# A change to a kernel

A Trainium2 kernel in Tile. Each change is traced through the code before it is run; then its result is given, and at the end why.

## The inputs

From the reference program:

~~~python
D_MODEL = 1024
BATCH = 1
SEQ = 256
DEPTH = 1
HEAD_DIM = 64
N_Q_HEADS = 8
N_KV_HEADS = 2
Q_PER_KV = N_Q_HEADS // N_KV_HEADS
ATTN_WIDTH = N_Q_HEADS * HEAD_DIM
KV_WIDTH = N_KV_HEADS * HEAD_DIM
WINDOW = 128
ATTN_BLOCK = WINDOW
ROPE_THETA = 10000.0
CONV_WIDTH = D_MODEL - ATTN_WIDTH
CONV_K = 3
IN_PROJ_WIDTH = ATTN_WIDTH + 2 * KV_WIDTH + 3 * CONV_WIDTH
SPLITS = (ATTN_WIDTH, ATTN_WIDTH + KV_WIDTH, ATTN_WIDTH + 2 * KV_WIDTH,
          ATTN_WIDTH + 2 * KV_WIDTH + CONV_WIDTH, ATTN_WIDTH + 2 * KV_WIDTH + 2 * CONV_WIDTH)
PEER_HEADS = 8
PEER_KEYS = 128
PEER_EXPERTS = PEER_KEYS * PEER_KEYS
PEER_TOPK = 16
PEER_QDIM = 256
PEER_HALF = PEER_QDIM // 2
PEER_CHUNK = 128
N_MOD = 6
EPS = 1e-6
NEG = -1e30
N_META = 16
S5_WIDTH = D_MODEL // 2
S5_GROUP = 16
S5_GROUPS = S5_WIDTH // S5_GROUP
S5_STATE = 64
DT_MIN = 1e-3
DT_MAX = 1e-1
M_HEADS = 4
M_DK = D_MODEL // 8
M_DV = D_MODEL // 4
M_QK_WIDTH = M_HEADS * M_DK
M_V_WIDTH = M_HEADS * M_DV
M_CHUNK = 64
def setup_inputs(seed=0):
    out = dict(first_inputs(seed))
    for name, value in second_inputs(seed + 1).items():
        if name != "x":
            out[name + "_2"] = value
    return out
def setup_inputs(seed=0):
    import zlib
    import numpy as np
    out = dict(_drawn_inputs(seed))
    spreads = {}
    factors = {'norm1_g': 6.857,
     'q_norm_g': 8.0,
     'k_norm_g': 8.0,
     'sinks': 64.0,
     'attn_out_g': 8.0,
     'conv_out_g': 8.0,
     'norm2_g': 8.0,
     'peer_wq': 3.906,
     'peer_subkeys': 3.933,
     'peer_u': 4.337,
     'peer_v': 3.873,
     'qk_conv_b_2': 8.0,
     's5_lambda_re_2': 64.0,
     's5_lambda_im_2': 58.248,
     's5_log_dt_2': 60.952,
     's5_b_re_2': 64.0,
     's5_b_im_2': 64.0,
     's5_c_re_2': 64.0,
     's5_c_im_2': 64.0,
     'm_norm_g_2': 7.803,
     'ln1_b_2': 2.681,
     'b_up_2': 4.607,
     'ln2_b_2': 2.759}
    for name, (base, spread) in spreads.items():
        noise = np.random.default_rng([zlib.crc32(name.encode()), seed]).standard_normal(out[name].shape)
        drawn = base * np.exp(spread * noise) if base else spread * noise
        out[name] = __import__('jax').numpy.asarray(drawn.astype(out[name].dtype))
    for name, factor in factors.items():
        out[name] = (out[name] * factor).astype(out[name].dtype)
    return out
~~~

## The kernel

This version passes the check below. Parts that the changes do not touch are left out, as marked.

~~~python
from collections import deque
from contextlib import ExitStack
import concourse.bass as bass
import concourse.tile as tile
from concourse import mybir
F32 = mybir.dt.float32
F32R = mybir.dt.float32r
F16 = mybir.dt.float16
I32 = mybir.dt.int32
U32 = mybir.dt.uint32
AF = mybir.ActivationFunctionType
ALU = mybir.AluOpType
AX = mybir.AxisListType
PSUM = bass.MemoryType.PSUM
# ... lines 15 to 25 left out
HEAD_ORDER = [0, 4, 1, 5, 2, 6, 3, 7]
VEC = {}
_n = 0
for _name, _w in (
    ("ada_b", 48), ("norm1_g", 8), ("norm2_g", 8), ("attn_g", 4), ("conv_g", 4),
    ("conv_w", 12), ("ln0_g", 8), ("ln0_b", 8), ("b_u", 4), ("b_q", 4), ("b_k", 4), ("b_v", 8),
# ... lines 32 to 37 left out
NVEC = _n
ROW = {}
_n = 0
for _name, _w in (("qkg", 640), ("sinks", 8), ("mask0", 128), ("mask1", 256)):
    ROW[_name] = (_n, _w)
# ... lines 43 to 49 stand in the diff
DRAIN_AT = 4
LEAD = 2
EARLY = (127,)
QKV_LOADS = ((), (2,), (), (2, 4), (2,), (4,), (2,), ())
# ... lines 54 to 60 stand in the diff
TP = 4
LEAD_DVE = ((), (1, 3))
# ... lines 63 to 72 stand in the diff
NC = sum(n * w for _, n, w in CAND)
class K:
    def __init__(self, ctx, tc, a, out, tap=None):
        self.tc, self.nc, self.a, self.out = tc, tc.nc, a, out
        self.tap = tap or (lambda name, ap: None)
        p = lambda name, bufs=1, **kw: ctx.enter_context(tc.tile_pool(name=name, bufs=bufs, **kw))
# ... lines 79 to 96 left out
    def over(self, side, name, **kw):
        self.stacks[side].close()
        return self.stacks[side].enter_context(self.tc.tile_pool(name=name, bufs=1, side=side, **kw))
# ... lines 100 to 104 left out
    def bank(self, name="bk"):
        return self.ps.tile([128, 512], F32, tag="b", name=name, bufs=4)
# ... lines 107 to 110 left out
    def sums(self, name):
        return [[self.single(name) for _ in range(2)] for _ in range(2)]
    def pair(self, name, n):
        x = self.rr.tile([128, 16 * K1], F32R, tag="rr", name=name)
        w = n if n % 32 == 0 else K1
        x = x[:, 0:16 * w].rearrange("p (z k t) -> p z k t", z=2, k=8)
        return x[:, 0, :, 0:n], x[:, 1, :, 0:n]
# ... lines 118 to 123 left out
    def named(self, name, n, half=0):
        if name not in self.areas:
            self.areas[name] = self.area(n, half)
        return self.areas[name]
# ... lines 128 to 137 left out
    def vec(self, name, i=0, n=1):
        o, _ = VEC[name]
        return self.vecs[:, o + i:o + i + n]
    def row(self, name, i=0, n=None):
# ... lines 142 to 145 left out
    def load(self, src, name="raw", n=1024, ring=None):
        if ring:
            t = ring[0]
            ring.rotate(-1)
        else:
            t = self.load_tile(name)
        self.issue(t[:, 0:n], src)
        return t
# ... lines 154 to 170 left out
        self.last_lo = x
        return hi, lo
    def stream(self, src, n=1024, ring=None, o=0):
        return self.split_tile(self.load(src, n=n, ring=ring), n, o)
    def split_into(self, hi, lo, x, act=False):
        if act:
            self.nc.scalar.activation(out=hi, in_=x, func=AF.Copy)
        else:
            self.nc.vector.tensor_copy(out=hi, in_=x)
        return self.nc.vector.tensor_tensor(out=lo, in0=x, in1=hi.bitcast(F32), op=ALU.subtract)
    def mm3(self, out, w, x, first, last, before=None):
        mm = self.nc.tensor.matmul
        i = mm(out, lhsT=w[0], rhs=x[0], start=first, stop=False)
        if before is not None:
            self.after(i, before)
        mm(out, lhsT=w[0], rhs=x[1], start=False, stop=False)
        return mm(out, lhsT=w[1], rhs=x[0], start=False, stop=last)
    def after(self, x, y):
        self.tc.add_manual_dep(x.ins, y.ins.name, mybir.DependencyInfo(
            mybir.DependencyClass.NoSync, mybir.DependencyReason.DATA), reason="order")
# ... lines 191 to 203 left out
    def rms_scale(self, ssq, n, width, eps):
        v = self.work(20, "rs_v", 3)[:, 0:n]
        self.nc.vector.tensor_scalar(
            out=v, in0=ssq, scalar1=1.0 / width, scalar2=eps, op0=ALU.mult, op1=ALU.add
        )
        return self.rsqrt(v)
# ... lines 210 to 218 left out
    def transposed(self, xn, k):
        if k % 2 == 0:
            self.tp = self.bank("tp")
        b = self.tp[:, (k % 2) * 256:(k % 2) * 256 + 256]
        for t in range(2):
            self.nc.tensor.transpose(
                b[:, t * 128:t * 128 + 128], xn[:, t, k * 128:k * 128 + 128], self.ident
            )
        return b
    def lead_in(self, xn, scale, bias, hi, lo, f, tiles, m=0):
        nc = self.nc
        w = [x.rearrange("p (k f) -> p k f", k=8) for x in tiles]
        banks = [self.single("lead") for _ in w]
        for t in range(2):
            o = m + 128 * t
            c = slice(o if t else 0, o + 128)
            for k in range(8):
                if k % TP == 0:
                    tp = self.bank("tp")
                    for i in range(TP):
                        nc.tensor.transpose(
                            tp[:, i * 128:i * 128 + 128], xn[:, t, (k + i) * 128:(k + i) * 128 + 128], self.ident
                        )
                b = tp[:, (k % TP) * 128:(k % TP) * 128 + 128]
                y, z, u = f[:, k, o:o + 128], scale[:, k:k + 1], bias[:, k:k + 1]
                if k % 4 in LEAD_DVE[t]:
                    nc.vector.tensor_scalar(out=y, in0=b, scalar1=z, scalar2=u, op0=ALU.mult, op1=ALU.add)
                else:
                    x = nc.scalar.activation(out=y, in_=b, func=AF.Identity, scale=z, bias=u)
# ... lines 248 to 251 left out
        c = slice(m, m + 256)
        for k in range(8):
            x = self.split_into(hi[:, k, c], lo[:, k, c], f[:, k, c])
# ... lines 255 to 257 left out
    def setup(self):
# ... lines 259 to 264 left out
        self.x1 = self.area(2048, 1).rearrange("p (t d) -> p t d", t=2)
# ... lines 266 to 270 left out
        nc.sync.dma_start(out=self.x1, in_=a["x"].rearrange("(t p) d -> p t d", p=128))
# ... lines 272 to 275 left out
    def silu_row(self, row):
        nc = self.nc
        nc.sync.dma_start(out=row, in_=self.a["c"].to_broadcast([128, 1024]))
        nc.scalar.activation(out=row, in_=row, func=AF.Silu)
        self.c_row = row
    def silu_row_at_once(self, row):
        nc, b = self.nc, self.wide("c_row")
        nc.sync.dma_start(out=row[0:1], in_=self.a["c"])
        for h in range(2):
            nc.tensor.matmul(
                b[:, h, :], lhsT=self.ones[0:1, :], rhs=row[0:1, 512 * h:512 * h + 512], start=True, stop=True
# ... lines 287 to 305 stand in the diff
        nc.vector.tensor_tensor(
            out=cols, in0=self.ada[:, 8 * m:8 * m + 8], in1=self.vec("ada_b", 8 * m, 8), op=ALU.add
        )
        for h in range(2):
            b = self.bank("ada_g")
# ... lines 311 to 317 left out
            nc.scalar.activation(out=g[:, h * 512:h * 512 + 512], in_=b, func=AF.Copy)
    def modulation(self, m, norm, name, k=0, n=8):
        nc, s = self.nc, slice(k, k + n)
# ... lines 321 to 326 left out
        sc, sh = self.mod
        i = 8 * m + k
        nc.vector.tensor_tensor(out=sh[:, s], in0=self.ada[:, i:i + n], in1=self.vec("ada_b", i, n), op=ALU.add)
        if n == 1:
            nc.vector.scalar_tensor_tensor(
                out=sc[:, s], in0=self.ada[:, i + 8:i + 9], scalar=self.mod1[:, s], in1=self.vec(norm, k),
                op0=ALU.add, op1=ALU.mult,
            )
        else:
            nc.vector.tensor_tensor(out=sc[:, s], in0=self.ada[:, i + 8:i + 8 + n], in1=self.mod1[:, s], op=ALU.add)
            nc.vector.tensor_tensor(out=sc[:, s], in0=sc[:, s], in1=self.vec(norm, k, n), op=ALU.mult)
        return sc, sh
    def rms_square(self, x, t, i, ssq, dve=False):
        junk = self.named("junk", 1024)[:, i * 256:i * 256 + 256]
        x, s = x[:, t, i * 256:i * 256 + 256], ssq[:, 4 * t + i:4 * t + i + 1]
        if dve:
            self.nc.vector.scalar_tensor_tensor(
                out=junk, in0=x, scalar=1.0, in1=x, op0=ALU.mult, op1=ALU.mult, accum_out=s
            )
        else:
            self.nc.scalar.activation(out=junk, in_=x, func=AF.Square, accum_out=s)
    def rms_rows(self, x, t, ssq, xn):
        nc = self.nc
        s = self.work(20, "rs_s", 3)[:, 0:1]
        nc.vector.tensor_reduce(out=s, in_=ssq[:, 4 * t:4 * t + 4], axis=AX.X, op=ALU.add)
        r = self.rms_scale(s, 1, 1024.0, 1e-6)
        s = 512 * t
        if t:
            self.hold(nc.vector.tensor_scalar(
# ... lines 356 to 362 stand in the diff
            for i in range(5):
# ... lines 364 to 373 stand in the diff
                    s = slice(i * 256 - 256, i * 256)
                    (nc.vector if t else ADD0(nc)).tensor_tensor(
                        out=self.x1[:, t, s], in0=us.pop(i - 1), in1=self.x1[:, t, s], op=ALU.add
                    )
                    quarter(t, i - 1)
            row(t)
# ... lines 380 to 401 left out
    def sin_cos(self, ang, tmp, sin, cos):
# ... lines 403 to 405 left out
        nc.scalar.activation(out=cos, in_=tmp, func=AF.Sin, scale=-1.0, bias=self.half_pi)
    def first_block(self):
        nc, a = self.nc, self.a
        self.rows = self.area(NROW, 1)
# ... lines 410 to 417 stand in the diff
        for t in range(2):
            for i in range(4):
                self.rms_square(self.x1, t, i, ssq[0])
            self.rms_rows(self.x1, t, ssq[0], xn)
        ws = {}
        for k in range(8):
            for per in QKV_LOADS[k]:
                i = ws.setdefault(per, [])
                i.append(self.qkv_load(len(i), per))
            for m in range(2):
                self.ada_col(m, k, self.ring)
            sc, sh = self.modulation(0, "norm1_g", "mod1", k, 1)
            nc.scalar.activation(
# ... lines 431 to 437 stand in the diff
                self.qkv_tile(kw, ws[4][k // 4], k // 4, 4)
        self.tap("h1hi", self.h1)
        self.issue(self.rows, a["rows"])
        self.in_order = False
# ... lines 442 to 448 stand in the diff
        wo = [[w[:, 0, :], w[:, 1, :]] for w in (self.wide("wo"), self.wide("wo"))]
        def term(i, k0):
            self.aux_steps()
            self.pops(POPS[12 + i + 4 - k0])
            return [z[:, k0 + i, :] for z in self.mg], self.stream(a["sA"][18 + k0 + i], ring=self.wring)
        self.sum_rows(wo, 4, lambda i: term(i, 4), held=0)
        part = self.named("qk_qr", 2560, 1)[:, 0:2048].rearrange("p (t d) -> p t d", t=2)
        for t in range(2):
            for h in range(2):
                nc.scalar.activation(
                    out=part[:, t, h * 512:h * 512 + 512], in_=wo[t][h], func=AF.Copy, scale=self.rc[:, t:t + 1]
                )
# ... lines 461 to 476 stand in the diff
        self.tap("x1", self.x1)
# ... lines 478 to 484 stand in the diff
        n = i if per == 2 else 4 + i
        w = self.load_tile() if n < 3 else self.st.tile([128, W], F32R, tag="hi", name="raw_hi", bufs=3)[:, 0:1024].bitcast(F32)
        self.issue(w, self.a["sA"][n])
        return w.rearrange("p (k f) -> p k f", k=per)
    def qkv_tile(self, out, w, i, per):
        for kk in range(per):
            k = per * i + kk
            for t in range(2):
                self.last = self.nc.tensor.matmul(
                    out[:, t, 0:1024 // per], lhsT=self.h1[:, k, t * 128:t * 128 + 128], rhs=w[:, kk, :],
                    start=k == 0, stop=k == 7,
                )
    def aux_steps(self):
        for _ in range(self.aux_n.pop(0) if self.aux_n else len(self.aux)):
            if self.aux:
                self.ada_col(*self.aux.pop(0))
    def conv_branch(self):
        nc = self.nc
        hp = self.area(4 * 258).rearrange("p (c t) -> p c t", c=4)
        y = self.area(1024).rearrange("p (c t) -> p c t", c=4)
        nc.vector.memset(hp[:, :, 0:2], 0.0)
# ... lines 506 to 524 stand in the diff
        self.ssq_b = self.wide("cvq")[:, :, 0]
        for c in range(4):
            b = feat(6 + 3 * c)
            cc = self.f256("cc")
            nc.scalar.activation(out=cc, in_=b, func=AF.Copy)
# ... lines 530 to 533 left out
            nc.scalar.activation(out=cb, in_=b, func=AF.Copy)
            nc.vector.tensor_scalar(
                out=y[:, c, :], in0=hp[:, c, 0:256], scalar1=self.vec("conv_w", c), scalar2=None, op0=ALU.mult
            )
            for j in (1, 2):
                nc.vector.scalar_tensor_tensor(
                    out=y[:, c, :], in0=hp[:, c, j:j + 256], scalar=self.vec("conv_w", 4 * j + c),
# ... lines 541 to 545 left out
        self.mg = self.pair("mg", 256)
        for c in range(4):
            h = self.f256("h_f")
            nc.scalar.activation(out=h, in_=y[:, c, :], func=AF.Copy, scale=self.vec("conv_g", c))
            self.split_into(self.mg[0][:, 4 + c, :], self.mg[1][:, 4 + c, :], h)
        self.rc = self.rms_scale(self.ssq_b, 2, 512.0, 1e-6)
# ... lines 552 to 560 left out
    def attention_parts(self):
        two = lambda n, x: x.rearrange("p (t n) -> p t n", t=2)
        both = self.named("qk_qr", 2560, 1)
        A = self.att = {n: two(n, x) for n, x in (
            ("qk", both[:, 0:1280]), ("qr", both[:, 1280:2560]), ("tmp", self.area(1280, 1)))}
        A["v"] = two("v", self.area(256, 1))
        A["qT"] = self.area(1024, 1).rearrange("p (c n) -> p c n", c=4)
        A["kT"] = self.area(256, 1)
        A["ao"] = two("ao", self.area(1024, 1))
        A["s"] = [self.named(n, 0).rearrange("p (h k) -> p h k", h=8) for n in ("junk", "xn")]
# ... lines 571 to 573 left out
        for n, w in (("ssq", 20), ("den", 16), ("nm", 16), ("es", 16), ("ssq2", 2), ("m", 16)):
            A[n] = self.sm(w, "at_" + n)
        q = lambda fn, *args: self.later(0, fn, *args)
        for t in range(2):
            q(self.at_squares, t)
        q(self.at_rms)
        for t in range(2):
            q(self.at_scale, t)
# ... lines 582 to 592 stand in the diff
        q(self.at_weights, 0, 0)
        q(self.at_values, 0)
        q(self.at_weights, 1, 0)
        q(self.at_weights, 1, 1)
# ... lines 597 to 600 left out
    def pops(self, n):
        for _ in range(min(n, len(self.queue))):
            _, fn, args = self.queue.popleft()
            fn(*args)
    def at_squares(self, t):
        nc, A = self.nc, self.att
# ... lines 607 to 609 left out
        nc.vector.tensor_reduce(
            out=A["ssq"][:, t * 10:t * 10 + 10], in_=tmp[:, t, :].rearrange("p (h d) -> p h d", d=64),
            axis=AX.X, op=ALU.add,
        )
    def at_rms(self):
        self.att["r"] = self.rms_scale(self.att["ssq"], 20, 64.0, 1e-6)
    def at_scale(self, t):
        nc, A = self.nc, self.att
        qk, tt = A["qk"], self.nc.vector.tensor_tensor
        rt = A["r"][:, t * 10:t * 10 + 10].unsqueeze(2)
        for x, o, h, h0 in ((self.qb[t], 0, 8, 0), (self.kvb[t][:, 0:128], 512, 2, 8)):
            tt(
                out=qk[:, t, o:o + 64 * h].rearrange("p (h d) -> p h d", d=64),
                in0=x.rearrange("p (h d) -> p h d", d=64), in1=rt[:, h0:h0 + h].to_broadcast([128, h, 64]),
                op=ALU.mult,
            )
        nc.scalar.activation(out=A["v"][:, t, :], in_=self.kvb[t][:, 128:256], func=AF.Copy)
        tt(out=qk[:, t, :], in0=qk[:, t, :], in1=self.row("qkg"), op=ALU.mult)
    def at_rope(self, t):
        A, tt = self.att, self.nc.vector.tensor_tensor
        x, y, z = (A[n][:, t, :].rearrange("p (h s d) -> p h s d", s=2, d=32) for n in ("qk", "qr", "tmp"))
        cos = self.cos[:, t, :].unsqueeze(1).to_broadcast([128, 10, 32])
        sin = self.sin[:, t, :].unsqueeze(1).to_broadcast([128, 10, 32])
        tt(out=y[:, :, 0, :], in0=x[:, :, 0, :], in1=cos, op=ALU.mult)
        tt(out=z[:, :, 0, :], in0=x[:, :, 1, :], in1=sin, op=ALU.mult)
        tt(out=y[:, :, 0, :], in0=y[:, :, 0, :], in1=z[:, :, 0, :], op=ALU.subtract)
        tt(out=y[:, :, 1, :], in0=x[:, :, 1, :], in1=cos, op=ALU.mult)
        tt(out=z[:, :, 1, :], in0=x[:, :, 0, :], in1=sin, op=ALU.mult)
        tt(out=y[:, :, 1, :], in0=y[:, :, 1, :], in1=z[:, :, 1, :], op=ALU.add)
    def at_transpose(self, t):
        nc, A = self.nc, self.att
        b = self.bank("qT")
        for c in range(4):
            nc.tensor.transpose(b[:, c * 128:c * 128 + 128], A["qr"][:, t, c * 128:c * 128 + 128], self.ident)
        nc.scalar.activation(
            out=A["qT"][:, :, t * 128:t * 128 + 128], in_=b.rearrange("p (c n) -> p c n", c=4), func=AF.Copy
        )
        b = self.bank("kT")
        nc.tensor.transpose(b[:, 0:128], A["qr"][:, t, 512:640], self.ident)
        nc.scalar.activation(out=A["kT"][:, t * 128:t * 128 + 128], in_=b[:, 0:128], func=AF.Copy)
    def at_scores(self, n, h0):
        nc, A = self.nc, self.att
# ... lines 652 to 668 stand in the diff
        m8 = A["m"][:, c8]
        nc.vector.tensor_reduce(out=m8, in_=A["s"][n], axis=AX.X, op=ALU.max)
        nc.vector.tensor_tensor(out=m8, in0=m8, in1=self.row("sinks"), op=ALU.max)
        nc.vector.tensor_scalar(out=A["nm"][:, c8], in0=m8, scalar1=-1.0, scalar2=None, op0=ALU.mult)
        nc.vector.tensor_tensor(out=A["es"][:, c8], in0=self.row("sinks"), in1=m8, op=ALU.subtract)
    def at_exp(self, n):
        nc, A = self.nc, self.att
        c8 = slice(8 * n, 8 * n + 8)
        den, es, s = A["den"], A["es"], A["s"][n]
        nc.scalar.activation(out=es[:, c8], in_=es[:, c8], func=AF.Exp)
        for h in range(8):
            i = 8 * n + h
            nc.scalar.activation(
                out=s[:, h, :], in_=s[:, h, :], func=AF.Exp, bias=A["nm"][:, i:i + 1], accum_out=den[:, i:i + 1]
# ... lines 683 to 685 left out
    def at_weights(self, n, j):
        nc, A = self.nc, self.att
        for h0 in (0, 4):
            b = self.bank("eT")
            for h in range(4):
                nc.tensor.transpose(
                    b[:, h * 128:h * 128 + 128], A["s"][n][:, h0 + h, j * 128:j * 128 + 128], self.ident
                )
            nc.scalar.activation(
                out=A["eT"][n][:, j, h0:h0 + 4, :], in_=b.rearrange("p (h q) -> p h q", h=4), func=AF.Copy
            )
    def at_values(self, n):
        nc, A = self.nc, self.att
        ob = self.bank("ob")
        for h in range(8):
            g = h // 4
            for j in range(n + 1):
                nc.tensor.matmul(
                    ob[:, h * 64:h * 64 + 64], lhsT=A["eT"][n][:, j, h, :], rhs=A["v"][:, j, g * 64:g * 64 + 64],
                    start=j == 0, stop=j == n,
                )
        ao = A["ao"][:, n, :]
        nc.vector.tensor_tensor(
            out=ao.rearrange("p (h d) -> p h d", d=64), in0=ob.rearrange("p (h d) -> p h d", d=64),
            in1=A["den"][:, 8 * n:8 * n + 8].unsqueeze(2).to_broadcast([128, 8, 64]), op=ALU.mult,
        )
        nc.scalar.activation(
            out=A["tmp"][:, n, 0:512], in_=ao, func=AF.Square, accum_out=A["ssq2"][:, n:n + 1]
        )
# ... lines 715 to 724 stand in the diff
        for n in range(2):
            nc.tensor.transpose(b[:, n * 128:n * 128 + 128], ao[:, n, c * 128:c * 128 + 128], self.ident)
        h = self.f256("h_f")
        nc.scalar.activation(out=h, in_=b[:, 0:256], func=AF.Copy, scale=self.vec("attn_g", c))
        self.split_into(self.mg[0][:, c, :], self.mg[1][:, c, :], h)
    def later(self, cost, fn, *args):
        self.queue.append((cost, fn, args))
# ... lines 732 to 737 left out
    def drain(self):
        while self.queue:
            _, fn, args = self.queue.popleft()
            fn(*args)
    def routing(self):
        nc, a = self.nc, self.a
        hi, lo = self.h2
# ... lines 745 to 748 left out
        sc = ar(4096).rearrange("p (t n k) -> p t n k", t=2, n=16)
        rt = self.rt = {"sc": sc}
# ... lines 751 to 761 left out
        for n0 in range(0, 16, 4):
            qs = []
            for n in range(n0, n0 + 4):
                if n < LEAD:
                    b = self.lead[n]
                else:
                    w = [x.rearrange("p (k f) -> p k f", k=8) for x in self.stream(a["sA"][26 + n])]
                    b = self.bank("pq")
                    for k in range(8):
                        self.mm3(b[:, 0:256], [x[:, k, :] for x in w], [hi[:, k, :], lo[:, k, :]], k == 0, k == 7)
                q = self.f256("peer_q")
                nc.scalar.activation(out=q, in_=b[:, 0:256], func=AF.Copy)
                qs.append(q)
                self.pump(1.3)
            for t in range(2):
                b = self.bank("psc")
# ... lines 778 to 782 left out
                nc.scalar.activation(
                    out=sc[:, t, n0:n0 + 4, :], in_=b.rearrange("p (n k) -> p n k", n=4), func=AF.Copy
                )
            for t in range(2):
                for n in range(n0, n0 + 4):
                    self.later(1.0, self.top16, sc[:, t, n, :], rt["vals"][:, t, n, :], rt["idu"][:, t, n, :], 128)
        self.in_order = False
        self.tap("sc", sc)
        for t in range(2):
            self.later(1.0, self.candidates, t)
# ... lines 793 to 927 left out
    def expert_out(self, j):
        nc = self.nc
        v = self.stream(self.a["v"][j])
# ... lines 931 to 933 left out
        nc.scalar.activation(out=whi, in_=w, func=AF.Copy)
        nc.vector.tensor_tensor(out=wlo, in0=w, in1=whi.bitcast(F32), op=ALU.subtract)
        return (whi, wlo), v
    def rows_of(self, acc, t, x, v, first, last, before=None, halves=(0, 1)):
        x = [z[:, t * 128:t * 128 + 128] for z in x]
        for h in halves:
            done = self.mm3(
                acc[t][h], x, [z[:, h * 512:h * 512 + 512] for z in v], first, last, before
            )
        self.last = done
        return done
    def sum_rows(self, acc, n, term, after=None, held=HELD):
        for i in range(n - held):
            x, v = term(i)
            for t in range(2):
                self.rows_of(acc, t, x, v, i == 0, i == n - 1)
            if after:
                after(i)
        last = [term(i) for i in range(n - held, n)]
        if held:
            x = self.nc.scalar.activation(out=self.work(1, "root"), in_=self.ones[:, 0:1], func=AF.Sqrt)
            self.after(x, self.last_hi)
        done = None
        for t, h in HALVES if held else ():
            for i, (x, v) in enumerate(last):
                before = done if i == 0 else None
                done = self.rows_of(acc, t, x, v, n == held and i == 0, i == held - 1, before, (h,))
    def experts(self):
# ... lines 962 to 971 left out
        acc = self.sums("pe")
        def after(j):
            if j == 63:
                self.open_lo()
            self.pump(0.9)
        self.sum_rows(acc, 128, lambda j: early.pop(j) if j in early else self.expert_out(j), after)
        self.drain()
        st = [self.work(12, "ln_st", 3) for _ in range(2)]
        self.add_gated(
            acc, self.gate2, lambda t, i: self.ln_stats(self.x1[:, t, :], i // 2, st[t]) if i % 2 else None,
            lambda t: self.norm_row(t, st[t]),
        )
    def open_lo(self):
# ... lines 985 to 989 left out
        self.x1 = self.ca([128, 2, 1024], "x1")
        nc.sync.dma_start(out=self.x1, in_=self.x1_dram)
        self.hT = self.pair("hT", L)
        self.later(6.0, self.meta_norm)
        self.later(1.0, lambda: self.silu_row(self.ca([128, 1024], "row")))
        self.gate2 = self.ca([128, 4 * L], "gate2", tag="u")[:, 0:1024]
# ... lines 996 to 1002 stand in the diff
        nc = self.nc
        self.x1_dram = nc.dram_tensor("x1", (128, 2, 1024), F32).ap()
        nc.sync.dma_start(out=self.x1_dram, in_=self.x1)
        self.open_lo()
        self.drain()
    def second_block(self):
# ... lines 1009 to 1014 left out
        h0 = self.x1
# ... lines 1016 to 1020 left out
        lead = self.lead_in(h0, self.vec("ln0_g", 0, 8), self.vec("ln0_b", 0, 8), *self.hT, f, ws, M)
# ... lines 1022 to 1025 left out
        for c in range(4):
            b = lead[c] if c < LEAD else self.project(c, L)
# ... lines 1028 to 1031 left out
        for p in range(16):
            self.later(2.8, self.s5_pair, p, u)
            if p:
                self.later(0, self.s5_read, p - 1, u)
            for step in steps[2 * p:2 * p + 2]:
                self.later(*step)
        self.later(0, self.s5_read, 15, u)
# ... lines 1039 to 1041 left out
        for c in range(8):
            last, vt = vt, self.values(c + 1) if c < 7 else None
            self.value_rows(c, last, v)
# ... lines 1045 to 1054 left out
        rows = cb([128, 2, 4, 256], "m_rows", tag="raw_qk")
        rest = list(self.queue)
        self.queue.clear()
        heads = self.mlstm_heads(qkc, v, rows)
        while heads or rest:
            for item in (heads.pop(0) if heads else []):
                self.later(*item)
            self.queue.extend(rest[:4])
            rest = rest[4:]
        for n, name in enumerate(("b_o", "b_gs", "b_gm")):
# ... lines 1065 to 1097 left out
        acc = self.sums("w_o")
        self.sum_rows(acc, 8, lambda k: ([mix[:, z, k, :] for z in range(2)], self.stream(a["wo"][k])))
        self.add_residual(acc, h0, self.norm_row)
        h1 = self.x1
# ... lines 1102 to 1107 left out
        acc = self.sums("ff")
# ... lines 1109 to 1136 left out
        def last(t, st):
# ... lines 1138 to 1272 left out
        ts, tt, act = nc.vector.tensor_scalar, nc.vector.tensor_tensor, nc.scalar.activation
# ... lines 1274 to 1440 left out
        ts, tt = nc.vector.tensor_scalar, nc.vector.tensor_tensor
# ... lines 1442 to 1446 left out
        tt(out=rad, in0=re, in1=dt, op=ALU.mult)
        nc.scalar.activation(out=rad, in_=rad, func=AF.Exp)
        tt(out=th, in0=im, in1=dt, op=ALU.mult)
        self.reduce_angle(th, k)
        self.sin_cos(th, k, si, co)
        tt(out=cr, in0=rad, in1=co, op=ALU.mult)
        ts(out=cr, in0=cr, scalar1=-1.0, scalar2=None, op0=ALU.add)
        tt(out=ci, in0=rad, in1=si, op=ALU.mult)
        tt(out=q, in0=re, in1=re, op=ALU.mult)
        tt(out=k, in0=im, in1=im, op=ALU.mult)
        tt(out=q, in0=q, in1=k, op=ALU.add)
        nc.vector.reciprocal(out=q, in_=q)
        tt(out=si, in0=cr, in1=re, op=ALU.mult)
        tt(out=k, in0=ci, in1=im, op=ALU.mult)
        tt(out=si, in0=si, in1=k, op=ALU.add)
        tt(out=co, in0=ci, in1=re, op=ALU.mult)
        tt(out=k, in0=cr, in1=im, op=ALU.mult)
        tt(out=co, in0=co, in1=k, op=ALU.subtract)
        tt(out=cr, in0=si, in1=q, op=ALU.mult)
        tt(out=ci, in0=co, in1=q, op=ALU.mult)
# ... lines 1467 to 1470 left out
        tt(out=x[0], in0=c_re, in1=cib, op=ALU.mult)
        tt(out=x[1], in0=c_im, in1=crb, op=ALU.mult)
        tt(out=x[0], in0=x[0], in1=x[1], op=ALU.add)
        tt(out=x[2], in0=c_im, in1=cib, op=ALU.mult)
        tt(out=c_re, in0=c_re, in1=crb, op=ALU.mult)
        tt(out=c_re, in0=c_re, in1=x[2], op=ALU.subtract)
# ... lines 1477 to 1479 left out
    def s5_turns(self, p):
# ... lines 1481 to 1492 left out
        nc.scalar.activation(out=cn, in_=fr, func=AF.Sin, scale=-TWO_PI, bias=self.half_pi)
    def s5_pair(self, p, u):
        nc = self.nc
        tt = nc.vector.tensor_tensor
        r0 = 32 * (p % 4)
        cn, sn = (x[:, p, :] for x in self.turn)
        bu = [self.single("bu")[:, 0:L] for _ in range(2)]
# ... lines 1500 to 1506 left out
        tt(out=wr, in0=bu[0], in1=cn, op=ALU.mult)
        tt(out=t1, in0=bu[1], in1=sn, op=ALU.mult)
        tt(out=wr, in0=wr, in1=t1, op=ALU.add)
        tt(out=wi, in0=bu[1], in1=cn, op=ALU.mult)
        tt(out=t1, in0=bu[0], in1=sn, op=ALU.mult)
        tt(out=wi, in0=wi, in1=t1, op=ALU.subtract)
        dec = self.s5c["rad"][:, p:p + 1].to_broadcast([128, L])
# ... lines 1514 to 1525 left out
    def s5_read(self, p, u):
# ... lines 1527 to 1529 left out
        if p % 4 == 0:
            self.yb = self.bank("s5y")[:, 0:256]
        yb = self.yb
        for z, x in enumerate((wr, wi)):
# ... lines 1534 to 1537 left out
        if p % 4 == 3:
# ... lines 1539 to 1543 left out
            self.split_into(self.yg[0][:, c, :], self.yg[1][:, c, :], y)
def lay_out(x):
    import numpy as np
    f32 = np.float32
    one = lambda n: np.asarray(x[n])[0]
    def stationary(w):
        k, f = w.shape
        return w.reshape(k // 128, 128, f // 128, 128).transpose(2, 1, 0, 3).reshape(f // 128, 128, k)
    def moving(w, n):
        k, f = w.shape
        return w.reshape(k // (128 * n), n, 128, f).transpose(0, 2, 1, 3).reshape(-1, 128, n * f)
    def cols(v):
        v = np.asarray(v).reshape(-1)
        return v.reshape(-1, 128).T
    out = {}
    w_in = one("w_in")
    qp = np.concatenate([np.arange(64) + 64 * h for h in HEAD_ORDER])
    conv = stationary(w_in[:, 768:]).reshape(3, 4, 128, 1024)
    sA = [
        moving(w_in[:, qp], 2), moving(w_in[:, 512:768], 4),
        conv[[1, 2, 0]].transpose(1, 0, 2, 3).reshape(12, 128, 1024),
        one("w_out").reshape(8, 128, 1024), stationary(one("peer_wq")),
    ]
    out["sA"] = np.concatenate(sA)
    out["x"] = np.asarray(x["x"])[0]
    out["pos"] = np.asarray(x["positions"])[0].reshape(2, 128).T
    out["ada"] = one("ada_w").reshape(1024, 48, 128).transpose(1, 2, 0)
    out["c"] = np.asarray(x["c"])
    out["subkeys"] = one("peer_subkeys").reshape(16, 128, 128).transpose(2, 0, 1)
    out["u"] = one("peer_u").reshape(128, 128, 8, 128).transpose(1, 3, 2, 0).reshape(128, 128, 1024)
    out["v"] = one("peer_v").reshape(128, 128, 1024).transpose(1, 0, 2)
    ident = np.eye(128, dtype=f32)
    iota = np.broadcast_to(np.arange(128, dtype=f32), (128, 128))
    invf = f32(10000.0) ** (-np.arange(0, 64, 2, dtype=f32) / f32(64))
    qi, kj = np.arange(128)[:, None], np.arange(256)[None, :]
    near = (qi + 128 - kj >= 0) & (qi + 128 - kj < 128)
    mask = np.where(near, f32(0), f32(-1e30))
    full = lambda v: np.broadcast_to(np.asarray(v, f32).reshape(1, -1), (128, np.size(v)))
    qkg = np.concatenate([np.tile(one("q_norm_g"), 8), np.tile(one("k_norm_g"), 2)])
    out["mats"] = np.concatenate([ident, iota, full(invf)], 1)
    out["rows"] = np.concatenate([full(qkg), full(one("sinks")), mask[:, 128:], mask], 1)
    two = lambda n: x[n + "_2"]
    b_in = np.asarray(two("b_in"))[0]
    b_if = np.zeros(128, f32)
    b_if[0:4], b_if[32:36] = b_in[3584:3588], b_in[3588:3592]
    s5 = lambda n: np.asarray(two(n))[0]
    given = {
        "ada_b": x["ada_b"], "norm1_g": x["norm1_g"], "norm2_g": x["norm2_g"],
        "attn_g": x["attn_out_g"], "conv_g": x["conv_out_g"], "conv_w": x["conv_w"],
        "ln0_g": two("ln0_g"), "ln0_b": two("ln0_b"), "b_u": b_in[0:512], "b_q": b_in[512:1024],
        "b_k": b_in[1024:1536], "b_v": b_in[1536:2560], "b_o": b_in[2560:3584], "b_if": b_if,
        "b_gs": b_in[3592:4616], "b_gm": b_in[4616:5640], "cw2": two("qk_conv_w"), "cb2": two("qk_conv_b"),
        "lam_re": s5("s5_lambda_re"), "lam_im": s5("s5_lambda_im"),
        "log_dt": np.repeat(s5("s5_log_dt"), 64), "s5_d": two("s5_d"), "mnorm_g": two("m_norm_g"),
        "ln1_g": two("ln1_g"), "ln1_b": two("ln1_b"), "b_up": two("b_up"),
    }
    out["vecs"] = np.concatenate([cols(given[n]) for n in VEC], 1)
    assert out["vecs"].shape[1] == NVEC
    lay_out_2(out, two, stationary)
    return {n: np.ascontiguousarray(v) for n, v in out.items()}
def lay_out_2(out, two, stationary):
# ... lines 1605 to 1607 left out
    out["sC"] = stationary(np.concatenate([w[:, 0:3584], w[:, 3592:5640]], 1))
    wif = np.zeros((128, 8, 36), f32)
    for z in range(2):
        wif[:, :, 32 * z:32 * z + 4] = w[:, 3584 + 4 * z:3588 + 4 * z].reshape(8, 128, 4).transpose(1, 0, 2)
    out["wif"] = wif.reshape(128, 288)
    glu = stationary(np.asarray(two("s5_w_glu"))[0])
    out["glu"] = glu.reshape(2, 8, 128, 512).transpose(1, 2, 0, 3).reshape(8, 128, 1024)
    out["mwo"] = stationary(np.asarray(two("m_w_out"))[0])
    out["wo"] = np.asarray(two("w_o"))[0].reshape(8, 128, 1024)
    out["up"] = stationary(np.asarray(two("w_up"))[0])
    out["down"] = np.asarray(two("w_down"))[0].reshape(32, 128, 1024)
# ... lines 1619 to 1624 left out
    out["sel"] = sel.reshape(4, 512)
    s5b = np.zeros((4, 2, 16, 2, 4, 2, 64), f32)
    s5c = np.zeros((2, 64, 2, 16, 2, 16), f32)
    for z, (bn, cn) in enumerate((("s5_b_re", "s5_c_re"), ("s5_b_im", "s5_c_im"))):
        bm = np.asarray(two(bn))[0].reshape(4, 4, 2, 64, 16)
        cm = np.asarray(two(cn))[0].reshape(16, 2, 16, 64)
# ... lines 1631 to 1633 left out
    out["s5b"] = s5b.reshape(128, 2, 4, 128)
    out["s5c"] = s5c.reshape(128, 2, 16, 32)
# ... lines 1636 to 1654 left out
def kernel(**inputs):
# ... lines 1656 to 1658 left out
    return r.results[0]["out_0"].reshape(1, T, D)
~~~

## The check

Each version is built for the chip and then run in the instruction-level simulator with its race detector on. The run must end, and the outputs must be finite and agree with the reference within bounds. A version can fail by a data race, a semaphore race, a deadlock, NaN or inf, wrong values, a read of memory that it has not written, or a refusal by the build. The simulator fills memory that was never written with NaN and refuses most reads of bytes that still belong to an earlier tile. Tile gives a tile its slot at its first write; tiles of one tag take their slots in the order in which the code first writes them, while other ready work may be reordered; a deadlock over slots is found when the kernel is built.

## Change 1, to the kernel above

~~~diff
--- before.py
+++ after.py
@@ -43,7 +43,6 @@
     _n += _w
 NROW = _n
 CAND = [(0, 1, 16), (1, 7, 8), (8, 8, 1)]
-POOLED = 3
 HELD = 3
 LATER = (3,)
 LATER_HI = (2, 6)
@@ -54,7 +53,6 @@
 NATIVE2 = (2,)
 AHEAD = 3
 TAP_ACT, ROWS_POOL, NORM_ACT, YIN_ACT = True, ((0, 0), (0, 1)), (1, 3), True
-PART_POOL = (1,)
 SQ_DVE = (1,)
 HALVES = ((0, 0), (0, 1), (1, 0), (1, 1))
 P_U, P_V, P_QK, P_S = 0.9, 2.5, 0.6, 2.4
@@ -63,10 +61,9 @@
 FREE = 2
 META = 0.5
 ADD0 = lambda nc: nc.vector
-NATIVE = (0, 1, 2, 3, 4, 5)
-POPS = (7, 0, 0, 0, 2, 3, 3, 3, 1, 1, 0, 1, 2, 2, 2, 2, 0, 0, 0, 0)
+POPS = (7, 0, 0, 2, 3, 2, 2, 0, 1, 1, 2, 1, 2, 1, 1, 1, 0, 0, 0, 0)
 RING, WRING, ARING = 6, 3, 3
-AUX = (0, 0, 0, 0, 1, 1, 1, 1, 2, 2, 2, 2, 4, 4, 4)
+AUX = (0, 0, 0, 1, 1, 1, 2, 2, 2, 2, 2, 2, 3, 3, 3)
 A_PUMP, B_PUMP = 1.8, 2.5
 K1, K1_BUFS = 288, 12
 W = 1024 + 32
@@ -287,19 +284,15 @@
             )
         nc.scalar.activation(out=row, in_=b.rearrange("p h n -> p (h n)"), func=AF.Silu)
         self.c_row = row
-    def ada_col(self, m, f, ring=None, pool=False, paced=False):
+    def ada_col(self, m, f, ring=None, paced=False):
         nc = self.nc
         x, i = self.load(self.a["ada"][8 * m + f], ring=ring), 8 * m + f
         col = self.ada[:, i:i + 1]
-        if pool:
-            nc.gpsimd.tensor_tensor(out=x, in0=x, in1=self.c_row, op=ALU.mult)
-            nc.scalar.activation(out=x, in_=x, func=AF.Copy, accum_out=col)
-        else:
-            x = nc.vector.scalar_tensor_tensor(
-                out=x, in0=x, scalar=1.0, in1=self.c_row, op0=ALU.mult, op1=ALU.mult, accum_out=col
-            )
-            if paced:
-                self.after(x, self.last_lo)
+        x = nc.vector.scalar_tensor_tensor(
+            out=x, in0=x, scalar=1.0, in1=self.c_row, op0=ALU.mult, op1=ALU.mult, accum_out=col
+        )
+        if paced:
+            self.after(x, self.last_lo)
     def ada_gate(self, m, g):
         nc = self.nc
         cols = self.sm(8, f"gate{m}")
@@ -356,7 +349,7 @@
                 out=xn[:, t, 0:s], in0=x[:, t, 0:s], scalar1=r, scalar2=None, op0=ALU.mult
             ))
         nc.scalar.activation(out=xn[:, t, s:1024], in_=x[:, t, s:1024], func=AF.Copy, scale=r)
-    def add_gated(self, acc, gate, quarter, row):
+    def add_gated(self, acc, gate, quarter, row, scale=None):
         nc = self.nc
         for t in range(2):
             us = {}
@@ -364,10 +357,13 @@
                 s = slice(i * 256, i * 256 + 256)
                 if i < 4:
                     us[i] = self.f256("gated")
-                    x = nc.vector.tensor_tensor(
-                        out=us[i], in0=acc[t][i // 2][:, (i % 2) * 256:(i % 2) * 256 + 256], in1=gate[:, s],
-                        op=ALU.mult,
-                    )
+                    y = acc[t][i // 2][:, (i % 2) * 256:(i % 2) * 256 + 256]
+                    if scale is None:
+                        x = nc.vector.tensor_tensor(out=us[i], in0=y, in1=gate[:, s], op=ALU.mult)
+                    else:
+                        x = nc.vector.scalar_tensor_tensor(
+                            out=us[i], in0=y, scalar=scale[:, t:t + 1], in1=gate[:, s], op0=ALU.mult, op1=ALU.mult
+                        )
                     if t and i == 0:
                         self.after(x, self.last_r)
                 if i:
@@ -410,8 +406,7 @@
         gate1 = self.area(1024)
         self.ring = deque(self.area(1024, 1) for _ in range(RING))
         self.ring += [self.area(1024) for _ in range(WRING)]
-        self.h1s = self.pair("h1", 256)
-        self.h1 = self.named("eT1", 2048).rearrange("p (k t) -> p k t", k=8)
+        self.h1 = self.pair("h1", 256)[0].bitcast(F32)
         qw, kw = self.wide("qw"), self.wide("kvw")
         ssq = [self.sm(8, f"ssq{i}") for i in range(2)]
         xn = self.named("xn", 2048).rearrange("p (t d) -> p t d", t=2)
@@ -431,7 +426,6 @@
                 out=self.h1[:, k, :], in_=self.transposed(xn, k), func=AF.Identity, scale=sc[:, k:k + 1],
                 bias=sh[:, k:k + 1],
             )
-            self.split_into(*(x[:, k, :] for x in self.h1s), self.h1[:, k, :])
             if k % 2:
                 self.qkv_tile(qw, ws[2][k // 2], k // 2, 2)
             if k % 4 == 3:
@@ -442,7 +436,7 @@
         self.rope_tables()
         self.qb, self.kvb = ([x[:, t, :] for t in range(2)] for x in (qw, kw))
         self.attention_parts()
-        self.aux = [(m, k, self.ring, k % 8 < POOLED) for m in (2, 3, 4) for k in range(8)]
+        self.aux = [(m, k, self.ring) for m in (2, 3, 4) for k in range(8)]
         self.aux_n = list(AUX)
         self.wring = deque(self.ring.popleft() for _ in range(len(self.ring) - ARING))
         self.conv_branch()
@@ -461,16 +455,16 @@
         self.drain()
         self.ada_gate(2, gate1)
         for t in range(2):
-            e = nc.gpsimd if t in PART_POOL else nc.vector
-            e.tensor_tensor(out=part[:, t, :], in0=part[:, t, :], in1=gate1, op=ALU.mult)
-            e.tensor_tensor(out=self.x1[:, t, :], in0=self.x1[:, t, :], in1=part[:, t, :], op=ALU.add)
+            tt = nc.vector.tensor_tensor
+            tt(out=part[:, t, :], in0=part[:, t, :], in1=gate1, op=ALU.mult)
+            tt(out=self.x1[:, t, :], in0=self.x1[:, t, :], in1=part[:, t, :], op=ALU.add)
         sc2, shift2 = self.modulation(3, "norm2_g", "mod2")
         self.banks("sums1")
         wo = self.sums("wo2")
         self.sum_rows(wo, 4, lambda i: term(i, 0))
         self.add_gated(
             wo, gate1, lambda t, i: self.rms_square(self.x1, t, i, ssq[1], t in SQ_DVE),
-            lambda t: self.rms_rows(self.x1, t, ssq[1], xn),
+            lambda t: self.rms_rows(self.x1, t, ssq[1], xn), self.ra,
         )
         self.x1_dram = nc.dram_tensor("x1", (128, 2, 1024), F32).ap()
         nc.sync.dma_start(out=self.x1_dram, in_=self.x1)
@@ -478,7 +472,7 @@
         self.h2 = self.pair("h2", 256)
         self.in_order = True
         self.lead = self.lead_in(
-            xn, sc2, shift2, *self.h2, self.h1, [self.load(a["sA"][26 + i], ring=self.wring) for i in range(LEAD)]
+            xn, sc2, shift2, *self.h2, self.named("eT1", 2048).rearrange("p (k t) -> p k t", k=8), [self.load(a["sA"][26 + i], ring=self.wring) for i in range(LEAD)]
         )
         self.tap("h2hi", self.h2[0].bitcast(F32))
     def qkv_load(self, i, per):
@@ -506,19 +500,11 @@
         def feat(i):
             self.pops(POPS[i - 6])
             b = self.bank("pf")[:, 0:256]
-            if i - 6 in NATIVE:
-                w = self.load(self.a["sA"][i], ring=self.wring).rearrange("p (k f) -> p k f", k=8)
-                for k in range(8):
-                    x = nc.tensor.matmul(b, lhsT=w[:, k, :], rhs=self.h1[:, k, :], start=k == 0, stop=k == 7)
-                    if k == 0:
-                        self.after(x, self.last)
-            else:
-                w = [x.rearrange("p (k f) -> p k f", k=8) for x in self.stream(self.a["sA"][i], ring=self.wring)]
-                for k in range(8):
-                    x = self.mm3(
-                        b, [x[:, k, :] for x in w], [x[:, k, :] for x in self.h1s], k == 0, k == 7,
-                        None if k else self.last,
-                    )
+            w = self.load(self.a["sA"][i], ring=self.wring).rearrange("p (k f) -> p k f", k=8)
+            for k in range(8):
+                x = nc.tensor.matmul(b, lhsT=w[:, k, :], rhs=self.h1[:, k, :], start=k == 0, stop=k == 7)
+                if k == 0:
+                    self.after(x, self.last)
             self.last = x
             self.aux_steps()
             return b
@@ -582,11 +568,10 @@
             q(self.at_rope, t)
         for t in range(2):
             q(self.at_transpose, t)
-        for h0 in (0, 4):
-            q(self.at_scores, 0, h0)
+        q(self.at_scores, 0, 0)
         q(self.at_max, 0)
         q(self.at_exp, 0)
-        for h0 in (0, 2, 4, 6):
+        for h0 in (0, 2):
             q(self.at_scores, 1, h0)
         q(self.at_max, 1)
         q(self.at_exp, 1)
@@ -652,17 +637,19 @@
         kw = 128 * (n + 1)
         per = 512 // kw
         mask = self.row(f"mask{n}")
-        b = self.bank("sc")
+        bs = [self.bank("sc") for _ in range(2)]
         for h in range(h0, h0 + per):
-            p0 = 64 * (h // 4)
-            nc.tensor.matmul(
-                b[:, (h - h0) * kw:(h - h0 + 1) * kw], lhsT=A["qT"][p0:p0 + 64, h % 4, n * 128:n * 128 + 128],
-                rhs=A["kT"][p0:p0 + 64, 0:kw], start=True, stop=True,
-            )
-        nc.vector.scalar_tensor_tensor(
-            out=A["s"][n][:, h0:h0 + per, :], in0=b.rearrange("p (h k) -> p h k", h=per), scalar=0.125,
-            in1=mask.unsqueeze(1).to_broadcast([128, per, kw]), op0=ALU.mult, op1=ALU.add,
-        )
+            for z, b in enumerate(bs):
+                p = slice(64 * z, 64 * z + 64)
+                nc.tensor.matmul(
+                    b[:, (h - h0) * kw:(h - h0 + 1) * kw], lhsT=A["qT"][p, h, n * 128:n * 128 + 128],
+                    rhs=A["kT"][p, 0:kw], start=True, stop=True,
+                )
+        for z, b in enumerate(bs):
+            nc.vector.scalar_tensor_tensor(
+                out=A["s"][n][:, h0 + 4 * z:h0 + 4 * z + per, :], in0=b.rearrange("p (h k) -> p h k", h=per),
+                scalar=0.125, in1=mask.unsqueeze(1).to_broadcast([128, per, kw]), op0=ALU.mult, op1=ALU.add,
+            )
     def at_max(self, n):
         nc, A = self.nc, self.att
         c8 = slice(8 * n, 8 * n + 8)
@@ -715,10 +702,7 @@
     def at_norm(self):
         nc, A = self.nc, self.att
         self.tap("attn", A["ao"])
-        ra = self.rms_scale(A["ssq2"], 2, 512.0, 1e-6)
-        for n in range(2):
-            ao = A["ao"][:, n, :]
-            nc.vector.tensor_scalar(out=ao, in0=ao, scalar1=ra[:, n:n + 1], scalar2=None, op0=ALU.mult)
+        self.ra = self.rms_scale(A["ssq2"], 2, 512.0, 1e-6)
     def at_out(self, c):
         nc, ao = self.nc, self.att["ao"]
         b = self.bank("aoT")
@@ -996,7 +980,7 @@
         free = self.ca([128, 2, 8, L], "free", tag="big", bufs=2).rearrange("p z c t -> p (z c t)")
         ring = deque(free[:, 1024 * i:1024 * i + 1024] for i in range(FREE))
         for k in range(8):
-            self.later(1.2, self.ada_col, 5, k, ring, False, True)
+            self.later(1.2, self.ada_col, 5, k, ring, True)
         self.later(2.0, self.ada_gate, 5, self.gate2)
         self.s5_prepare(free)
     def only_second(self):
~~~

### Trace

1. The diff in order:
 - `POOLED`, `PART_POOL` and `NATIVE` go; `POPS` and `AUX` get new numbers.
 - `ada_col` loses its `pool` argument and GpSimd path.
 - `add_gated` gains `scale`.
 - `self.h1` moves from area "eT1" to the hi half of an `rr` pair; its split goes.
 - `self.aux` entries become 3-tuples; the part sums leave GpSimd.
 - The second `add_gated` gets `self.ra`; `lead_in` names "eT1" itself.
 - `feat` uses plain fp32 matmuls for all 12 tiles.
 - `at_scores` uses two "b" banks per call, queued 1 + 2 times instead of 2 + 4.
 - `at_norm` keeps `ra` and no longer scales `ao`.
 - The late `ada_col` call drops one positional argument.

2. `AUX` sum: 3 zeros, 1·3, 2·6, 3·3 = 24, the length of `self.aux` (3·8). `feat` calls `aux_steps` 12 times and the first `sum_rows` calls it through `term` 4 times. After 15 calls the list is spent, all before `ada_gate(2, gate1)` and `modulation(3, ...)`. `*self.aux.pop(0)` gives (m, k, ring), matching `ada_col(self, m, f, ring=None, ...)`. The late call passes 5, k, ring, True, so True lands on `paced`. Each column still has one writer, now always `accum_out=col` on the Vector engine. The GpSimd multiply and its ScalarE accumulation leave together, so no half of a producer remains.

3. `POPS` against the queue. The queue holds squares 2, rms 1, scale and rope 4 (7), transposes 2 (9), scores 1, max, exp (12), scores 2, max, exp (16), weights, values, weights, weights (20). Lines 597 to 600 are left out; the definitions suggest values(1), `at_norm` and four `at_out`, 26 in all. The first 12 `POPS` sum to 7+0+0+2+3+2+2+0+1+1+2+1 = 21; the next four to 5, also 26. Does any `at_out` run before `self.mg` exists? On that count item 21 is values(1), while `self.mg = self.pair("mg", 256)` follows the last `feat`. `self.drain()` catches any remainder before the attention sum.

4. `self.h1` is now `self.pair("h1", 256)[0].bitcast(F32)`. With n = 256, w = 256, the slice is 4096 wide and viewed [z=2, k=8, t=256]; half 0 gives [128, 8, 256]. The writer is `out=self.h1[:, k, :]` for k = 0..7; readers are `qkv_tile` after each k group and `feat`. For k = 1, `qkv_tile(qw, ..., 0, 2)` reads k 0 and 1, both written. At k = 7 the kv tile reads 4..7, all written. The lo half is never written; does anything read it? `self.h1s` was read by the split and the non-native branch, both removed. Matmuls take fp32 views on both sides. The `rr` pair count is unchanged, because `self.h1s` was already such a pair.

5. "eT1" used to be created in `first_block` by `self.named("eT1", 2048)`. Its first printed use is now in `lead_in`, but attention's `A["eT"]` comes from lines 571 to 573, left out. `named` uses its n only on first creation, so a size 0 there would matter; the printed lines do not show it. If that line gives the 2048 columns that `A["eT"][1]` (2·8·128) needs, the area total is unchanged. At `lead_in`, `f[:, k, o:o + 128]` covers k = 0..7, o = 0 and 128, exactly the 2048 columns. Every element is written before `split_into` reads it, and attention's reads of that area are tracked. Separating `h1` from it also removes an overlap with `at_weights(1, j)`.

6. `feat`, tile 6: load through `self.wring`, view [128, 8, 128], eight matmuls with start at k = 0 and stop at k = 7 into 256 columns of one bank. Tile 17 is the same. The k = 0 edge points to `self.last`, an earlier matmul; `self.last = x` then follows, so edges always point backwards and form no cycle. Queue functions run by `pops` in `feat` stand between the tile groups of `feat`, each a complete accumulation. The weight tensor on disk is unsplit, so fp32 is the right view.

7. `at_scores(0, 0)`: kw = 128, per = 4, h = 0..3. For z = 0 partitions 0..63 of chunk h hold query head h; for z = 1 partitions 64..127 hold head h+4, by `HEAD_ORDER`. `kT` partitions match kv head z. Bank z receives columns 0..511. Outputs go to `s` heads 0..3 and 4..7, all eight. For n = 1, kw = 256, per = 2: h0 = 0 writes heads 0, 1, 4, 5 and h0 = 2 writes 2, 3, 6, 7, again all eight before `at_max`.

8. Do the two row tiles collide? The Trainium skill's PSUM page says two TensorE writes from different row tiles of one tiling mode into one bank × quadrant raise a collision, which queue order does not prevent. Here `bs` holds two distinct live "b" tiles: row tile 0 writes only `bs[0]`, row tile 64 only `bs[1]`. Each matmul is its own start/stop group, so clearing bits loses no sum. A bank passes to another tile only after its Vector read. With `bufs=4`, two "sc" banks plus a "pf" bank being evacuated make three, and both "sc" banks are written before either read in code, with no need for a fifth. No slot cycle appears.

9. The score read: `in0` from PSUM and the mask from SBUF, one PSUM tensor input, output SBUF. In `add_gated` the scaled form takes `in0` PSUM, `in1` gate SBUF and a [128, 1] scalar; it is legal. `x` is bound in both branches for `self.after(x, self.last_r)`.

10. Does the deferred scale keep the mathematics? `mg[0..3]` is now ao·attn_g without the row factor. The second `sum_rows` covers only `k0 = 0`, the attention chunks; accumulator t has tokens as partitions. `scale[:, t:t + 1]` multiplies each token row by its factor, and the factor commutes with a feature matmul. The conv half keeps `rc`, applied separately into `part`. Column n of `ssq2` belongs to token block n, the same index.

11. Life of `ra`: a work tile from `rms_scale`, whose "rs_v" tag has 3 buffers; `rsqrt`'s lines are left out. After `at_norm`, the calls are `rms_rows(0)`, the last `ra` reads at t = 1, then `rms_rows(1)`. One `rms_scale` call falls between creation and last read. `rc` has that distance: created at the end of `conv_branch`, one `at_norm` call, then read into `part`. Whatever tags `rsqrt` rotates, a value crossing one further two-column call already has a slot, and `rms_rows` adds only "rs_s", so the new span demands no more turns.

12. The part sums on the Vector engine: `part` written by ScalarE, multiplied by `gate1`, then added into `x1`; data dependencies cover each, and three same-shape SBUF operands are legal.

13. Weighing: the riskiest new access is the pair of row-tiled score matmuls, closed by `bs = [self.bank("sc") for _ in range(2)]`; next is the longer life of `ra`, closed by the one-call distance. The residual doubt is the unprinted creation size of "eT1". The forecast is that the version passes.

Verdict before the run: it passes the check (chance of passing: 83 in 100).

### Result

The version passed the check. It also gave the right result on a Trainium2 chip.

## Why change 1 passed

A near version failed with a data race:

~~~text
PsumBankConflict: PSUM bank conflict (core 0): PE WRITE(sc_407) and the earlier PE WRITE(sc_407) both use PSUM bank 3, partitions 0-31, and nothing orders them: the earlier instruction is PE instruction #93 and engine PE is only synchronized with PE instructions through #79. PSUM collision: two Tensor Engine matmuls from different row tiles (stationary operands at SBUF partitions 0 and 64, tiling mode 64x128) write the same PSUM bank quadrant (partitions 0-127 and 0-127) without ordering. The PE array runs different row tiles of one tiling mode concurrently; on trn2 this is NRT error 1004 (PSUM_COLLISION) at 4 or more fp32 columns per matmul and silently wrong sums at 1-2 columns.
[cut]
~~~

From that version to this one (the hunks that bear on the fault; 7 others are left out):

~~~diff
--- before.py
+++ after.py
@@ -569,9 +569,8 @@
         for t in range(2):
             q(self.at_transpose, t)
-        for h0 in (0, 4):
-            q(self.at_scores, 0, h0)
+        q(self.at_scores, 0, 0)
         q(self.at_max, 0)
         q(self.at_exp, 0)
-        for h0 in (0, 2, 4, 6):
+        for h0 in (0, 2):
             q(self.at_scores, 1, h0)
         q(self.at_max, 1)
@@ -639,15 +638,17 @@
         per = 512 // kw
         mask = self.row(f"mask{n}")
-        b = self.bank("sc")
+        bs = [self.bank("sc") for _ in range(2)]
         for h in range(h0, h0 + per):
-            p0 = 64 * (h % 2)
-            nc.tensor.matmul(
-                b[:, (h - h0) * kw:(h - h0 + 1) * kw], lhsT=A["qT"][p0:p0 + 64, h // 2, n * 128:n * 128 + 128],
-                rhs=A["kT"][p0:p0 + 64, 0:kw], start=True, stop=True,
-            )
-        nc.vector.scalar_tensor_tensor(
-            out=A["s"][n][:, h0:h0 + per, :], in0=b.rearrange("p (h k) -> p h k", h=per), scalar=0.125,
-            in1=mask.unsqueeze(1).to_broadcast([128, per, kw]), op0=ALU.mult, op1=ALU.add,
-        )
+            for z, b in enumerate(bs):
+                p = slice(64 * z, 64 * z + 64)
+                nc.tensor.matmul(
+                    b[:, (h - h0) * kw:(h - h0 + 1) * kw], lhsT=A["qT"][p, h, n * 128:n * 128 + 128],
+                    rhs=A["kT"][p, 0:kw], start=True, stop=True,
+                )
+        for z, b in enumerate(bs):
+            nc.vector.scalar_tensor_tensor(
+                out=A["s"][n][:, h0 + 4 * z:h0 + 4 * z + per, :], in0=b.rearrange("p (h k) -> p h k", h=per),
+                scalar=0.125, in1=mask.unsqueeze(1).to_broadcast([128, per, kw]), op0=ALU.mult, op1=ALU.add,
+            )
     def at_max(self, n):
         nc, A = self.nc, self.att
~~~

The easiest place to break is `at_scores`, which now issues matmuls from row tiles at partitions 0 and 64 in turn. The line that keeps it right is `bs = [self.bank("sc") for _ in range(2)]`. With `for z, b in enumerate(bs)` and `p = slice(64 * z, 64 * z + 64)`, the first bank receives only the stationary operands at partition 0 and the second only those at 64.

The near version had one `b = self.bank("sc")` and `p0 = 64 * (h % 2)`. Its adjacent heads wrote one bank from the two row tiles. The message names exactly this: two PE writes to `sc_407`, bank 3, stationary operands at partitions 0 and 64, the earlier of them PE instruction #93, while PE is synchronized only with PE instructions through #79. The rule comes from the message and the Trainium skill's PSUM page: different row tiles may not access one bank at the same time, and software must keep them apart. Disjoint columns do not help.

The kernel before the change also used one bank, but `p0 = 64 * (h // 4)` with `per` of 4 or 2 kept each call inside one row tile.

The outputs still fill all heads: `h0` 0 gives heads 0 to 7 for n = 0; `h0` 0 and 2 give 0, 1, 4, 5 and 2, 3, 6, 7 for n = 1.

The deferred `ra` is sound, since a token's factor commutes with the output matmul.

The trace in hindsight. The forecast was right. Step 8 decided it, asking whether row tiles meet in a bank and closing on the two banks. Step 1 is false in "The second `add_gated` gets `self.ra`": of the two printed calls, the one in `first_block` runs first and gets it; the later one in `experts` passes no scale. The sums recount: `AUX` 24, `POPS` 21 then 5, queue 26. Steps 3, 5 and 11 rested in part on left-out lines: the queue's tail, the creation of "eT1" and the body of `rsqrt`. The pass settles that this size and the longer life of `ra` hold. Step 5 treats the separation of `h1` from "eT1" as a benefit; it likely is needed, as `at_weights(1, 0)`, item 19, is popped before `feat` tile 16 reads `self.h1`. Keeping them together was not run in this version.

To carry over. To carry over: when score matmuls for different heads are interleaved or regrouped, list for every PSUM bank the start partitions of the stationary operands written to it, and check that unordered matmuls from different row tiles of one tiling mode never share a bank × quadrant.
